# A change to a kernel

A Trainium2 kernel in raw Bass. Each change is traced through the code before it is run; then its result is given, and at the end why.

## The inputs

From the reference program:

~~~python
D_MODEL = 1024
BATCH = 1
SEQ = 512
DEPTH = 1
N_META = 16
CHUNK = 64
N_PAD = CHUNK - N_META
GLA_HEADS = 4
GLA_DK = 128
GLA_DV = 256
GLA_KEY = GLA_HEADS * GLA_DK
GLA_VAL = GLA_HEADS * GLA_DV
GATE_RANK = 16
GATE_TAU = 16.0
SSM_WIDTH = D_MODEL
SSM_GROUP = 16
SSM_GROUPS = SSM_WIDTH // SSM_GROUP
SSM_STATE = 64
D_FF = 4 * D_MODEL
EPS = 1e-6
Q_END = GLA_KEY
K_END = Q_END + GLA_KEY
V_END = K_END + GLA_VAL
R_END = V_END + GLA_VAL
A_END = R_END + GATE_RANK
U_END = A_END + SSM_WIDTH
G1_END = U_END + D_MODEL
IN_WIDTH = G1_END + D_MODEL
N_HEADS = 8
QK_NOPE_DIM = 64
QK_ROPE_DIM = 32
V_HEAD_DIM = 64
Q_LORA_RANK = 384
KV_LORA_RANK = 256
ROPE_BASE = 10000.0
Q_BLOCK = 128
QK_DIM = QK_NOPE_DIM + QK_ROPE_DIM
ATTN_WIDTH = N_HEADS * V_HEAD_DIM
CONV_CHANNELS = 512
CONV_KERNEL = 31
N_GROUPS = 4
EXPERTS_PER_GROUP = 8
TOP_K_IN_GROUP = 2
D_EXPERT = 128
IN_COLS = Q_LORA_RANK + KV_LORA_RANK + QK_ROPE_DIM + 2 * CONV_CHANNELS + 2 * D_MODEL
def setup_inputs(seed=0):
    out = dict(first_inputs(seed))
    for name, value in second_inputs(seed + 1).items():
        if name != "x":
            out[name + "_2"] = value
    return out
def setup_inputs(seed=0):
    import zlib
    import numpy as np
    out = dict(_drawn_inputs(seed))
    spreads = {}
    factors = {'a_re': 8.0,
     'b_re': 3.301,
     'b_im': 3.365,
     'c_re': 3.314,
     'c_im': 3.359,
     'b_glu': 4.515,
     'ada_b_2': 5.447,
     'norm1_g_2': 8.0,
     'norm2_g_2': 8.0,
     'q_norm_g_2': 8.0,
     'w_uq_2': 4.716,
     'kv_norm_g_2': 8.0,
     'conv_b_2': 8.0,
     'conv_ln_g_2': 8.0,
     'conv_ln_b_2': 8.0,
     'router_group_b_2': 8.0,
     'router_expert_b_2': 8.0,
     'final_norm_g_2': 2.754}
    for name, (base, spread) in spreads.items():
        noise = np.random.default_rng([zlib.crc32(name.encode()), seed]).standard_normal(out[name].shape)
        drawn = base * np.exp(spread * noise) if base else spread * noise
        out[name] = __import__('jax').numpy.asarray(drawn.astype(out[name].dtype))
    for name, factor in factors.items():
        out[name] = (out[name] * factor).astype(out[name].dtype)
    return out
~~~

## The kernel

This version passes the check below. Parts that the changes do not touch are left out, as marked.

~~~python
from contextlib import ExitStack
import math
import numpy as np
import concourse.bass as bass
from concourse import mybir
F32 = mybir.dt.float32
I32 = mybir.dt.int32
U32 = mybir.dt.uint32
F32R = mybir.dt.float32r
BF16 = mybir.dt.bfloat16
ALU = mybir.AluOpType
ACT = mybir.ActivationFunctionType
# ... lines 13 to 20 left out
PREP = 1152 + 576
# ... lines 22 to 54 left out
NB = 7
# ... lines 56 to 63 left out
ROW = 1024 + 8
# ... lines 65 to 79 left out
    def sig(self, *names):
        self.n += 1
        for name in names:
            self.table[name] = (self.sem, self.n)
        return self.sem, 1
    def own(self):
        return self.sem, self.n
    def end(self, *name):
        self.table[name] = (self.sem, self.n)
    def wait_ge(self, sem, value):
        if value > self.met.get(sem.name, 0):
            self.g.wait_ge(sem, value)
            self.met[sem.name] = value
class Banks:
    def __init__(self, banks):
        self.banks, self.place = banks, {}
# ... lines 96 to 100 left out
        before = self.tenant.get(i)
# ... lines 102 to 105 left out
    def close(self, *tile):
        self.open.discard(tile)
        i = self.place[tile]
        self.order.remove(i)
        self.order.append(i)
    def at(self, *tile):
        return self.banks[self.place[tile]][:, :]
def program(nc, W, wmoe, mcst, vecs, cst, xT, wal, wgu, bc, rw, posr, posc, xslot, yslot, prep, bbar, ushuf, yshuf, out):
    ctx = ExitStack()
    with ctx:
        MUL, ADD, SUB, MAX = ALU.mult, ALU.add, ALU.subtract, ALU.max
        def semaphore(name):
            return ctx.enter_context(nc.semaphore(name))
        pe_done, act_done, dve_done, pool_done = [semaphore(n) for n in ("pe_done", "act_done", "dve_done", "pool_done")]
        ring_landed = [semaphore(f"ring_landed{i}") for i in range(RING)]
        slot_landed = [semaphore(f"slot_landed{i}") for i in range(RING + 3)]
        block_landed = [semaphore(f"block_landed{i}") for i in range(2)]
        back_landed = [semaphore(f"back_landed{i}") for i in range(4)]
        x_landed = [semaphore(f"x_landed{i}") for i in range(4)]
# ... lines 125 to 130 stand in the diff
        us_landed = [semaphore(f"us_landed{i}") for i in range(2)]
        yb_landed = [semaphore(f"yb_landed{i}") for i in range(2)]
        bbar_stored, bbar_landed, own_landed = [semaphore(n) for n in ("bbar_stored", "bbar_landed", "own_landed")]
        iota_landed = semaphore("iota_landed")
        (vecs_landed, cst_landed, wal_landed, wgu_landed, bc_landed, pos_landed, route_landed, slots_cleared,
         rows_scattered, y_stored, out_stored) = [semaphore(n) for n in (
             "vecs_landed", "cst_landed", "wal_landed", "wgu_landed", "bc_landed", "pos_landed", "route_landed",
             "slots_cleared", "rows_scattered", "y_stored", "out_stored")]
# ... lines 139 to 141 left out
        def at(*name):
            if not counted:
                return values.get(name, (pe_done, 0))
            return values[name]
# ... lines 146 to 149 left out
        banks = Banks([ctx.enter_context(nc.psum_tensor(f"bank{i}", [128, 512], F32)) for i in range(8)])
# ... lines 151 to 157 left out
        def tile(name, at_, *dims, dt=F32):
            n = math.prod(dims)
            a = nc.alloc_sbuf_tensor_at(name, [128, n], dt, offset=base + 4 * at_)[:, :]
            if len(dims) == 2:
                a = a.rearrange("p (a b) -> p a b", b=dims[1])
            if len(dims) == 3:
                a = a.rearrange("p (a b c) -> p a b c", b=dims[1], c=dims[2])
            return a
# ... lines 166 to 168 left out
        def con(name):
            o, n = COFF[name]
            return ct[:, o:o + n]
        ident, ones, eps = con("ident"), con("ones"), con("eps")
# ... lines 173 to 178 left out
        zt = tile("zeros", 36376, ROW)
# ... lines 180 to 187 left out
        BC, EB, EA = tile("bc", 27600, 4, 512), tile("phasors", 33808, 9, 2, 32), tile("phasors8", 34384, 9, 2, 32)
        tP = tile("products_early", 29712, 1152)
# ... lines 190 to 195 stand in the diff
        BZ, BZ2 = BZ2[:, 0:1024].rearrange("p (q k m) -> p q k m", q=4, k=2), BZ2.rearrange("p (q x) -> p q x", q=4)
# ... lines 197 to 202 left out
        PK = [tile(f"weights_out{z}", 33808 + PREP * z, PREP) for z in range(2)]
        SZ = tile("mixed", 15552, 8, 512)
        sgz = [tile(f"sig_zs{z}", o, 512) for z, o in enumerate((19648, 34384, 36896, 36384))]
# ... lines 206 to 208 left out
        X, nrm, Z = tile("x", 4096, 8, 512), tile("norm_tmp", 8192, 4, 512), tile("z", 10240, 8, 512)
        rs, rs2 = nrm[:, 3, :], tile("ffn_scale", 36872, 512)
# ... lines 211 to 228 left out
        PB = [[tile(f"probs{z}{m}", o, 512) for m, o in enumerate(oo)]
              for z, oo in enumerate(((14336, 14848, 15360, 15872), (16384, 21112, 22648, 23160)))]
# ... lines 231 to 235 left out
        LT, L, HT = tile("logits_t", 10688, 512), tile("logits", 11200, 4, 36), tile("h_tokens", 11344, 4, ROW)
# ... lines 237 to 242 stand in the diff
        w3 = [tile(f"parts{z}", 22344 + 4096 * z, 2, 2048, dt=F32R) for z in range(2)]
        YS, PD = tile("block_out", 6160, 2, 512), tile("hidden", 7184, 2, 512)
        TH, TL = tile("hidden_high", 8208, 2, 256, dt=F32R), tile("hidden_low", 8720, 2, 256, dt=F32R)
        NS, NP, NG = RING + 3, 4, NB * 12
# ... lines 247 to 258 left out
        SET_OF = {c: (n, k) for n, cc in enumerate(SETS) for k, c in enumerate(cc)}
        def chunks(a):
            return a.rearrange("p (c t) -> p c t", t=64)
        def prepared(a, at_=0):
            d = a[:, 0:1152].rearrange("p (k x) -> p k x", k=2)
            e = a[:, 1152:PREP].rearrange("p (k q c) -> p k q c", k=2, q=4)
            return [d[:, k, :].rearrange("p (q j h) -> p q j h", q=4, j=9) for k in range(2)], e
        def by_token(k):
# ... lines 267 to 269 left out
        def b16(a):
            return a.unsqueeze(2).to_broadcast([128, 32, 16])
        def bc_(a, n):
            return a.unsqueeze(2).to_broadcast([128, 4, n])
        RO = {}
        _at = 0
# ... lines 276 to 282 stand in the diff
                _a = _a.rearrange("p (a b) -> p a b", b=_dims[1])
            if len(_dims) == 3:
                _a = _a.rearrange("p (a b c) -> p a b c", b=_dims[1], c=_dims[2])
            RO[_name] = _a
        LG, LE = L[:, :, 0:4], L[:, :, 4:36].rearrange("p m (g e) -> p m e g", g=4)
        ogf = RO["og"].rearrange("p m g -> p (m g)")
        def indexed(c):
            return bass.IndirectOffsetOnAxis(ap=IX[:, c:c + 1].bitcast(U32), axis=0)
        def tensor(g):
            p = Tally(g, pe_done, values)
            banks.begin()
            def fresh(*tile_):
                b, before = banks.take(*tile_)
                if before:
                    p.wait_ge(*at("free", *before))
                return b
            def mm(o, l, r, first, last_):
                return g.matmul(o, l, r, start=first, stop=last_, skip_group_check=True)
# ... lines 301 to 740 left out
            mm(b[:, 0:16], MCT[:, 0:128], ogf, True, True)
            mm(b[:, 16:32], ones, ogf, True, True).then_inc(*p.sig(("ranks",)))
# ... lines 743 to 750 left out
            def pick_block():
                p.wait_ge(*at("slot_hot"))
                p.wait_ge(*at("ht_out", 3))
                for hf in range(2):
                    b = fresh("xt", 0, hf)
                    for k in range(4):
                        for m in range(4):
                            c = slice(512 * hf + 128 * k, 512 * hf + 128 * k + 128)
# ... lines 759 to 764 stand in the diff
                    t = mm(b[:, 0:8], OH[:, m, :], HT[:, m, 1024:ROW], m == 0, m == 3)
                t.then_inc(*p.sig(("shares",)))
                banks.close("shares")
            def turn_block(n):
                for hf in range(2):
                    b = fresh("xt", n, hf)
                    p.wait_ge(block_landed[n % 2], 16 * ((n + 1) // 2))
                    for k in range(4):
                        t = g.transpose(b[:, 128 * k:128 * k + 128], XS[:, n % 2, 512 * hf + 128 * k:512 * hf + 128 * k + 128], ident)
# ... lines 774 to 794 left out
            def down(n, pr):
# ... lines 796 to 802 left out
                for hf in range(2):
                    b = banks.at("y", n, hf)
                    cols = slice(512 * hf, 512 * hf + 512)
# ... lines 806 to 812 left out
            for n in range(NB):
                for pr in range(4):
# ... lines 815 to 820 left out
                    if pr == 2 and n < NB - 1:
# ... lines 822 to 827 stand in the diff
                a.wait_ge(*landed(n))
                if ORDER[n] > 1:
                    a.wait_ge(*at("used", SPL[ORDER[n] - 2]))
                g.activation(wst[:, side(n), 0, :], ringt[:, n % RING, :], ACT.Copy).then_inc(*a.sig(("high", n)))
            def next_high(name, i):
                k = ORDER[UNIT[name, i]] + 1
                if k < len(SPL):
                    high(SPL[k])
            def copies(name, i, per, cuts, out_of, scale=None):
                for j in range(per * i, per * i + per):
                    for c in range(cuts):
                        a.wait_ge(*at(name, j, c))
                        b, o = banks.at(name, j, c), out_of(j, c)
                        if scale is None:
                            g.activation(o, b[:, 0:o.shape[1]], ACT.Copy).then_inc(*a.sig(("free", name, j, c), (name + "_out", j, c)))
                        else:
                            g.activation(o, b[:, 0:o.shape[1]], ACT.Copy, scale=scale).then_inc(*a.sig(("free", name, j, c), (name + "_out", j, c)))
# ... lines 845 to 852 left out
            def root_table():
                g.activation(small[:, 40:41], eps, ACT.Sqrt).then_inc(*a.sig())
            high(0)
            a.wait_ge(vecs_landed, 16)
            for k in range(8):
                a.wait_ge(x_landed[k // 2], 16)
                g.activation(xgh[:, k, :], HT0[:, k, :], ACT.Copy, scale=vec("g_mix_pre")[:, k:k + 1]).then_inc(*a.sig(("xg_high", k)))
# ... lines 860 to 863 left out
            root_table()
# ... lines 865 to 868 left out
            next_high("k", 1)
            a.wait_ge(*at("ms", "meta"))
            g.activation(rst[:, 0:16], banks.at("ms")[:, 16:32], ACT.Copy).then_inc(*a.sig(("free", "ms")))
            a.wait_ge(*at("ms", "scale"))
            g.activation(rst[:, 16:NT], banks.at("ms", "scale"), ACT.Copy).then_inc(*a.sig(("free", "ms", "scale"), ("rst",)))
            for k in range(8):
                a.wait_ge(*at("xn_value", k))
                g.activation(xnh[:, k, :], HT0[:, k, :], ACT.Copy).then_inc(*a.sig(("xn_high", k)))
            a.wait_ge(wal_landed, 16)
# ... lines 878 to 883 stand in the diff
            g.activation(rho8, mag, ACT.Exp, scale=8.0).then_inc(*a.sig(("rho8",)))
            g.activation(mag, mag, ACT.Exp).then_inc(*a.sig())
            g.activation(si, q1, ACT.Sin).then_inc(*a.sig())
# ... lines 887 to 893 stand in the diff
                    o = VV[:, m, 512 * half:512 * half + 512] if m < 4 else VM[0:16, 512 * half:512 * half + 512]
                    b = banks.at("v", half, m)
                    a.wait_ge(*at("v", half, m))
                    g.activation(o, b if m < 4 else b[0:16, :], ACT.Copy).then_inc(*a.sig(("free", "v", half, m), ("v_out", half, m)))
            v_out(0)
            for h in range(4):
                for z, (lo, hi) in enumerate(HALVES):
                    a.wait_ge(*at("gate", h, z))
                    g.activation(e1[:, h, lo:hi], banks.at("gate", h, z)[:, 0:hi - lo], ACT.Abs, bias=bg[:, h:h + 1]).then_inc(*a.sig(("gate_abs", h, z)))
            next_high("v", 2)
# ... lines 904 to 909 left out
            next_high("v", 3)
            v_out(1)
            def decays(h):
# ... lines 913 to 919 left out
                a.wait_ge(*at("out_decay", h))
# ... lines 921 to 926 stand in the diff
                for j in (2 * i, 2 * i + 1):
                    for c in range(2):
                        a.wait_ge(*at("u", j, c))
                        o = U[:, j, :, 33 * c:33 * c + 33].rearrange("p s c -> p c s")
                        g.activation(o, in_chunks(banks.at("u", j, c)[:, 0:264]), ACT.Copy).then_inc(*a.sig(("free", "u", j, c), ("u_out", j, c)))
                    a.wait_ge(*a.own())
                    g.dma_start(ushuf[j].rearrange("s p c -> p s c"), U[:, j, :, :]).then_inc(u_stored, 16)
            def gate_r(i):
                for j in (2 * i, 2 * i + 1):
# ... lines 936 to 943 left out
                    g.activation(rt[2 * z + 1], b, ACT.Copy).then_inc(*a.sig(("free", "r", j, 0), ("r_out", j)))
# ... lines 945 to 957 left out
            for h in range(4):
# ... lines 959 to 962 left out
                g.activation(kst, banks.at("kst", h).rearrange("p (a m) -> p a m", a=4), ACT.Copy).then_inc(*a.sig(("free", "kst", h)))
                a.wait_ge(*at("ksm", h))
                g.activation(ksm[0:16, :], banks.at("ksm", h)[0:16, 0:128], ACT.Copy).then_inc(*a.sig(("free", "ksm", h), ("k_meta", h)))
# ... lines 966 to 980 left out
            def spread(cb):
# ... lines 982 to 986 left out
                for k in range(2):
                    for e in range(2):
                        r = slice(64 * e, 64 * e + 64)
                        x = BB[r, k, 64 * cb:64 * cb + 64].rearrange("p (q h) -> p q h", q=4)
                        g.activation(BZ2[r, :, 128 * k + e:128 * k + e + 121:8], x, ACT.Copy, scale=1.0 - 2 * k).then_inc(*a.sig(("b_spread", cb)))
# ... lines 992 to 1293 left out
            def tokens(name, o, m):
                for hf in range(2):
                    a.wait_ge(*at(name, m, hf))
                    g.activation(o[:, m, 512 * hf:512 * hf + 512], banks.at(name, m, hf), ACT.Copy).then_inc(
# ... lines 1298 to 1306 left out
            g.activation(RO["eg"], RO["eg"], ACT.Exp).then_inc(*a.sig())
            g.activation(RO["exx"], RO["exx"], ACT.Exp).then_inc(*a.sig(("exps",)))
# ... lines 1309 to 1311 left out
            def part(c):
# ... lines 1313 to 1322 left out
                g.activation(parts[y][:, 0, :], slots[c % NS], ACT.Copy).then_inc(*a.sig(("part_high", c)))
            def turn_block(n):
                z = n % 2
                for hf in range(2):
# ... lines 1327 to 1329 left out
                    g.activation(XH[z][:, 4 * hf:4 * hf + 4, :], banks.at("xt", n, hf).rearrange("p (k m) -> p k m", k=4), ACT.Copy).then_inc(
                        *a.sig(("xt_high", n, hf)))
            def turn_hidden(n, pr):
# ... lines 1333 to 1335 left out
                g.activation(TH[:, pr % 2, :], banks.at("th", n, pr)[:, 0:256], ACT.Copy).then_inc(*a.sig(("th_high", n, pr)))
# ... lines 1337 to 1348 left out
            part(0)
# ... lines 1350 to 1355 stand in the diff
                    before = (n, pr - 1) if pr else (n - 1, 3)
# ... lines 1357 to 1361 left out
                        parts_for(PLACE[before[0], "dn", before[1]])
# ... lines 1363 to 1368 stand in the diff
                g.activation(XTK[:, m, :], HT[:, m, 0:1024], ACT.Square, accum_out=c).then_inc(*a.sig())
                a.wait_ge(*a.own())
                g.activation(c, c, ACT.Sqrt, scale=1.0 / 1024, bias=eps).then_inc(*a.sig(("y_root", m)))
        def low(t, g, n):
# ... lines 1373 to 1378 stand in the diff
                k = ORDER[UNIT[name, i]] + 1
                if k < len(SPL) and SPL[k] not in POOL_LOW:
                    low(v, g, SPL[k])
# ... lines 1382 to 1392 left out
            def k_out(j):
                for c, (lo, hi) in enumerate(HALVES):
# ... lines 1395 to 1398 left out
            for k in range(8):
                v.wait_ge(*at("xg_high", k))
                g.scalar_tensor_tensor(out=xgl[:, k, :], in0=HT0[:, k, :], scalar=vec("g_mix_pre")[:, k:k + 1], in1=xgh[:, k, :].bitcast(F32),
                                       op0=MUL, op1=SUB).then_inc(*v.sig(("xg", k)))
# ... lines 1403 to 1413 left out
            for k in range(9):
# ... lines 1415 to 1417 left out
                if k % 2:
                    v.wait_ge(*at("xn_high", k - 1))
                    g.tensor_tensor(xnl[:, k - 1, :], HT0[:, k - 1, :], xnh[:, k - 1, :].bitcast(F32), SUB).then_inc(*v.sig(("xn", k - 1)))
# ... lines 1421 to 1424 left out
            g.tensor_tensor(wall, walt, walh.bitcast(F32), SUB).then_inc(*v.sig(("wal",)))
            def alow_out():
                for h, (lo, hi) in enumerate(HALVES):
                    v.wait_ge(*at("alow", h))
                    g.tensor_copy(alow[0:16, lo:hi], banks.at("alow", h)[0:16, 0:hi - lo]).then_inc(*v.sig(("free", "alow", h), ("a_low",)))
# ... lines 1430 to 1440 left out
            def product(o, x, y):
# ... lines 1442 to 1449 left out
                g.tensor_tensor(o[:, :, 0, :], t[0], t[1], SUB).then_inc(*v.sig())
# ... lines 1451 to 1462 left out
            def phasors(x):
# ... lines 1464 to 1484 stand in the diff
                pw = [PW[:, :, k, gs].rearrange("p j g -> p g j").unsqueeze(3).to_broadcast([128, 4, 9, 16]) for k in range(2)]
                c_r, c_i = [x[:, gs, :].unsqueeze(2).to_broadcast([128, 4, 9, 16]) for x in (cr, ci)]
                t = [tD[:, k, :].rearrange("p (g j h) -> p g j h", g=4, j=9) for k in range(2)]
                if cb == 0:
                    v.wait_ge(bc_landed, 16)
                if cb > 1:
                    v.wait_ge(weights_stored[z], 16 * (cb // 2))
                for k, (x, y, op) in enumerate(((0, 1, SUB), (1, 0, ADD))):
                    v.wait_ge(*v.own())
                    g.tensor_tensor(t[0], pw[x], c_r, MUL).then_inc(*v.sig())
                    g.tensor_tensor(t[1], pw[y], c_i, MUL).then_inc(*v.sig())
                    v.wait_ge(*v.own())
                    g.tensor_tensor(WO[z][:, k, :], tD[:, 0, :], tD[:, 1, :], op).then_inc(*v.sig(("weights_out", cb)))
# ... lines 1498 to 1500 left out
            g.tensor_tensor(th, ai, dt_, MUL).then_inc(*v.sig())
# ... lines 1502 to 1507 stand in the diff
            g.memset(PW[:, 0, 1, :], 0.0).then_inc(*v.sig())
            for x in (EB, EA):
# ... lines 1510 to 1514 left out
            g.tensor_copy(EA[:, 1, 0, :], co).then_inc(*v.sig())
# ... lines 1516 to 1552 stand in the diff
                v.wait_ge(*at("log_gate", h))
                if h > 1:
# ... lines 1555 to 1559 left out
                g.tensor_tensor_scan(cs, con("reset"), cs, 0.0, MUL, ADD).then_inc(*v.sig())
                v.wait_ge(*v.own())
                cx = chunks(cs[:, 16:NT])
                g.tensor_tensor(chunks(ex0), cx, cx[:, :, 32:33].to_broadcast([128, 8, 64]), SUB).then_inc(*v.sig(("in_decay", h)))
                g.tensor_tensor(chunks(ex1[:, 16:NT]), cx[:, :, 63:64].to_broadcast([128, 8, 64]), cx, SUB).then_inc(*v.sig())
                g.tensor_tensor(ex1[:, 0:16], cs[:, 15:16].to_broadcast([128, 16]), cs[:, 0:16], SUB).then_inc(*v.sig(("out_decay", h)))
# ... lines 1566 to 1581 left out
                    g.scalar_tensor_tensor(out=O[:, j, :], in0=O[:, j, :], scalar=vec("gla_norm_g")[:, j:j + 1], in1=QK[:, 2 * z + 1, :],
                                           op0=MUL, op1=MUL).then_inc(*v.sig(("head", h, dv)))
# ... lines 1584 to 1589 stand in the diff
            g.tensor_scalar(zr, lr, -1.0, None, ADD).then_inc(*v.sig())
# ... lines 1591 to 1607 left out
            g.tensor_tensor(q1, q1, q2, SUB).then_inc(*v.sig())
# ... lines 1609 to 1616 left out
            g.tensor_tensor(ta, ta, tb, SUB).then_inc(*v.sig())
# ... lines 1618 to 1626 left out
            next_low("u", 0)
            weights_out(5)
            for h in range(4):
# ... lines 1630 to 1634 left out
                for m in range(4):
                    c = slice(128 * m, 128 * m + 128)
                    g.copy_predicated(SC[:, z, c], con("tril").bitcast(I32), banks.at("scores", h)[:, c]).then_inc(
                        *v.sig(("free", "scores", h), ("masked", h)))
                if h < 3:
                    next_low("u", h + 1)
                else:
# ... lines 1642 to 1648 stand in the diff
                    v.wait_ge(*at("add", h, n))
# ... lines 1650 to 1658 left out
                if h == 0:
                    weights_out(6)
# ... lines 1661 to 1691 left out
            def scan(cb):
# ... lines 1693 to 1700 left out
                g.tensor_tensor(t[2], s[0], e[:, 1], MUL).then_inc(*v.sig(("free", "sx", cb, 0)))
                v.wait_ge(*at("sx", cb, 1))
                g.tensor_tensor(t[1], s[1], e[:, 1], MUL).then_inc(*v.sig())
                g.tensor_tensor(t[3], s[1], e[:, 0], MUL).then_inc(*v.sig(("free", "sx", cb, 1)))
                v.wait_ge(*v.own())
                g.tensor_tensor(Zs[:, 0, :], tr[:, 0, :], tr[:, 1, :], ADD).then_inc(*v.sig())
                g.tensor_tensor(Zs[:, 1, :], tr[:, 2, :], tr[:, 3, :], SUB).then_inc(*v.sig())
# ... lines 1708 to 1731 left out
            def y_out(cb):
# ... lines 1733 to 1813 left out
            def residual(name, after, gain, then=None):
# ... lines 1815 to 2078 left out
            def first_max(oh_, x, m, n, rev, *name):
                v.wait_ge(*v.own())
                g.tensor_tensor(oh_, x, bc_(m, n), ALU.is_equal).then_inc(*v.sig())
                v.wait_ge(*v.own())
                g.tensor_tensor(oh_, oh_, rev.unsqueeze(1).to_broadcast([128, 4, n]), MUL).then_inc(*v.sig())
                v.wait_ge(*v.own())
                g.tensor_reduce(RO["km"], oh_, AX, MAX).then_inc(*v.sig())
                v.wait_ge(*v.own())
                g.tensor_tensor(oh_, oh_, bc_(RO["km"], n), ALU.is_equal).then_inc(*v.sig(*name))
            og_, eg, es, es2, exx = RO["og"], RO["eg"], RO["es"], RO["es2"], RO["exx"]
            o1, o2, wn, rk, nb, s4, bgr, ixf = [RO[n] for n in ("o1", "o2", "wn", "rk", "nb", "s4", "bgr", "ixf")]
            v.wait_ge(*v.own())
            g.tensor_reduce(RO["gm"], LG, AX, MAX).then_inc(*v.sig())
            v.wait_ge(*v.own())
            g.tensor_tensor(eg, LG, bc_(RO["gm"], 4), SUB).then_inc(*v.sig())
# ... lines 2094 to 2113 left out
            g.tensor_scalar(bgr, blk, s4[:, 1:2], None, ALU.is_ge).then_inc(*v.sig())
            for q in (2, 3):
                v.wait_ge(*v.own())
                g.scalar_tensor_tensor(out=bgr, in0=blk, scalar=s4[:, q:q + 1], in1=bgr, op0=ALU.is_ge, op1=ADD).then_inc(*v.sig())
            v.wait_ge(*v.own())
            g.tensor_tensor(ixf, bgr.unsqueeze(2).to_broadcast([128, NB, 12]), mult.unsqueeze(1).to_broadcast([128, NB, 12]), MUL).then_inc(*v.sig())
            v.wait_ge(*v.own())
            g.tensor_tensor(ixf, ixf, off.unsqueeze(1).to_broadcast([128, NB, 12]), ADD).then_inc(*v.sig())
            v.wait_ge(*v.own())
            g.tensor_copy(IX[:, 4:4 + NB * 12], ixf.rearrange("p b u -> p (b u)")).then_inc(*v.sig(("weight_rows",)))
            g.tensor_scalar(RO["s128"], s4, 128.0, None, MUL).then_inc(*v.sig())
            v.wait_ge(*v.own())
            g.tensor_tensor(rk[:, 0:4, :], rk[:, 0:4, :], RO["s128"].unsqueeze(1).to_broadcast([128, 4, 4]), ADD).then_inc(*v.sig())
# ... lines 2127 to 2129 left out
            g.tensor_reduce(RO["sl"], rk[:, 0:4, :], AX, ADD).then_inc(*v.sig())
            v.wait_ge(*v.own())
            g.tensor_copy(IX[:, 0:4], RO["sl"]).then_inc(*v.sig(("token_rows",)))
# ... lines 2133 to 2138 stand in the diff
            v.wait_ge(*v.own())
            g.tensor_reduce(RO["m1"], es, AX, MAX).then_inc(*v.sig())
            v.wait_ge(*v.own())
            g.tensor_tensor(exx, es, bc_(RO["m1"], 8), SUB).then_inc(*v.sig(("exp_in",)))
            first_max(o1, es, RO["m1"], 8, con("rev8"))
# ... lines 2144 to 2146 left out
            g.tensor_reduce(RO["m2"], es2, AX, MAX).then_inc(*v.sig())
            first_max(o2, es2, RO["m2"], 8, con("rev8"))
# ... lines 2149 to 2153 left out
            g.tensor_reduce(RO["sg"], eg, AX, ADD).then_inc(*v.sig())
            v.wait_ge(*v.own())
            g.reciprocal(RO["gv"], RO["sg"]).then_inc(*v.sig())
            g.tensor_reduce(RO["sw"], wn, AX, ADD).then_inc(*v.sig())
            v.wait_ge(*v.own())
            g.reciprocal(RO["sw"], RO["sw"]).then_inc(*v.sig())
            v.wait_ge(*v.own())
            g.tensor_tensor(RO["sw"], RO["sw"], RO["gv"], MUL).then_inc(*v.sig())
            v.wait_ge(*v.own())
# ... lines 2163 to 2168 stand in the diff
                v.wait_ge(*at("part_high", c))
                g.tensor_tensor(parts[y][:, 1, :], slots[c % NS], parts[y][:, 0, :].bitcast(F32), SUB).then_inc(*v.sig(("part", c)))
            def turn_block(n):
                z = n % 2
                for hf in range(2):
                    v.wait_ge(*at("xt_high", n, hf))
                    k = slice(4 * hf, 4 * hf + 4)
                    b = banks.at("xt", n, hf).rearrange("p (k m) -> p k m", k=4)
                    g.tensor_tensor(XL[z][:, k, :], b, XH[z][:, k, :].bitcast(F32), SUB).then_inc(*v.sig(("free", "xt", n, hf), ("xt_split", n, hf)))
            def turn_hidden(n, pr):
                z = pr % 2
                v.wait_ge(*at("th_high", n, pr))
                g.tensor_tensor(TL[:, z, :], banks.at("th", n, pr)[:, 0:256], TH[:, z, :].bitcast(F32), SUB).then_inc(
                    *v.sig(("free", "th", n, pr), ("th_split", n, pr)))
            def hidden(n, pr):
# ... lines 2184 to 2186 left out
                c = XS[:, z, 1024 + 2 * pr:1026 + 2 * pr].unsqueeze(2).to_broadcast([128, 2, 128])
# ... lines 2188 to 2190 left out
                g.tensor_tensor(d[:, 0], d[:, 0], gu[:, :, 1, :], MUL).then_inc(*v.sig(("free", "gu", n, pr)))
                v.wait_ge(*v.own())
                g.tensor_tensor(d[:, 0], d[:, 0], c, MUL).then_inc(*v.sig(("hidden", n, pr)))
            def block_out(n):
                for hf in range(2):
                    v.wait_ge(*at("y", n, hf))
                    v.wait_ge(*at("rows_out", 0))
# ... lines 2198 to 2204 stand in the diff
                    part(upto[0])
# ... lines 2206 to 2213 left out
            for n in range(NB):
                for pr in range(4):
# ... lines 2216 to 2225 left out
                    if pr == 2 and n < NB - 1:
                        turn_block(n + 1)
            turn_hidden(NB - 1, 3)
            block_out(NB - 1)
            v.wait_ge(*at("rows_out", 1))
            def finish(m):
                y = HT[:, m, 0:1024]
                v.wait_ge(*at("y_root", m))
                g.reciprocal(ss[:, 4 + m:5 + m], ss[:, m:m + 1]).then_inc(*v.sig())
# ... lines 2235 to 2243 stand in the diff
        def gpsimd(g):
            q = Tally(g, pool_done, values)
            def next_low(name, i):
                k = ORDER[UNIT[name, i]] + 1
                if k < len(SPL) and SPL[k] in POOL_LOW:
                    q.wait_ge(*q.own())
                    low(q, g, SPL[k])
# ... lines 2251 to 2259 left out
            for k in (1, 3, 5, 7):
                q.wait_ge(*at("xn_high", k))
                q.wait_ge(*q.own())
# ... lines 2263 to 2283 stand in the diff
            q.wait_ge(*at("parameters"))
# ... lines 2285 to 2296 left out
            next_low("r", 3)
            gate_r(3)
            for i in range(4):
                next_low("zg", i)
            next_low("zs", 0)
            def residual(name):
# ... lines 2303 to 2308 left out
            for k in (1, 3, 5, 7):
                q.wait_ge(*at("h2_shifted", k))
                q.wait_ge(*q.own())
                g.tensor_tensor(hl2[:, k, :], mt[:, k, :], hh2[:, k, :].bitcast(F32), SUB).then_inc(*q.sig(("h2_split", k)))
# ... lines 2313 to 2322 left out
            g.tensor_copy(KH[64:96, :, :], kpe[64:96, :].unsqueeze(1).to_broadcast([32, 8, 512])).then_inc(*q.sig(("kpe_ready",)))
            next_low("uq", 1)
            for c in range(4):
                q.wait_ge(*at("conv_sig", c))
                q.wait_ge(*q.own())
                g.tensor_tensor(CO[:, c, :], CO[:, c, :], nrm[:, c % 2, :], MUL).then_inc(*q.sig(("conv_silu", c)))
# ... lines 2329 to 2340 left out
                gather(c)
# ... lines 2342 to 2348 stand in the diff
            q.wait_ge(*at("end", "routing", "act"))
# ... lines 2350 to 2359 stand in the diff
                if n >= RING:
# ... lines 2361 to 2374 left out
            load(RING)
# ... lines 2376 to 2381 stand in the diff
            s.wait_ge(*at("end", "gla", "act"))
# ... lines 2383 to 2385 left out
            def load_prepared(cb):
# ... lines 2387 to 2389 left out
                g.dma_start(PK[cb % 2], prep[cb]).then_inc(prep_landed[cb % 2], 16)
# ... lines 2391 to 2429 left out
            g.dma_start(iota, mcst[:, MC:MC + 128]).then_inc(iota_landed, 16)
# ... lines 2431 to 2438 left out
            load_block(1)
# ... lines 2440 to 2445 stand in the diff
                s.wait_ge(*at("out", "rows", m))
                g.dma_start(out[128 * m:128 * m + 128, :], HT[:, m, 0:1024]).then_inc(out_stored, 16)
# ... lines 2448 to 2482 left out
    own = p[:, None] % 8 == np.arange(8)[None, :]
# ... lines 2484 to 2539 left out
def kernel(**inputs):
# ... lines 2541 to 2544 left out
    args = {k: nc.dram_tensor(f"in_{k}", v.shape, mybir.dt.from_np(v.dtype), kind="ExternalInput").ap()
            for k, v in arrays.items()}
    args["xslot"] = nc.dram_tensor("xslot", (128 * NB, ROW), F32, kind="Internal").ap()
    args["yslot"] = nc.dram_tensor("yslot", (128 * NB, 1024), F32, kind="Internal").ap()
    args["prep"] = nc.dram_tensor("prep", (8, 128, PREP), F32, kind="Internal").ap()
    args["ushuf"] = nc.dram_tensor("ushuf", (8, 8, 128, 66), F32, kind="Internal").ap()
    args["yshuf"] = nc.dram_tensor("yshuf", (8, 8, 128, 64), F32, kind="Internal").ap()
    args["bbar"] = nc.dram_tensor("bbar", (128, 1024), F32, kind="Internal").ap()
    args["out"] = nc.dram_tensor("out_y", (512, 1024), F32, kind="ExternalOutput").ap()
# ... lines 2554 to 2556 left out
~~~

## The check

Each version is built for the chip and then run in the instruction-level simulator with its race detector on. The run must end, and the outputs must be finite and agree with the reference within bounds. A version can fail by a data race, a semaphore race, a deadlock, NaN or inf, wrong values, a read of memory that it has not written, or a refusal by the build. The simulator fills memory that was never written with NaN and refuses most reads of bytes that still belong to an earlier tile. The race detector takes semaphore waits and drains, with what follows from them, as order. Queue order serves between TensorE's matmuls and transposes, except in the row-tile case below; on another engine it does not order a compute instruction's write after an earlier compute instruction's read, whatever the distance. It also counts as data races, when nothing orders them, two engines on one PSUM bank and 32-partition quadrant, reads included; two matmuls from different row tiles of one tiling mode into one bank and quadrant; and two Pool instructions in which different Q7 cores both read or both write the same 16 partitions, the cores being counted from each operand's start partition. A wait on an engine's compute instruction covers its earlier compute instructions. Most reads of SBUF or PSUM bytes last written under another tensor's name are refused, padding included.

## Change 1, to the kernel above

~~~diff
--- before.py
+++ after.py
@@ -125,6 +125,7 @@
         res_landed = [semaphore(f"res_landed{i}") for i in range(2)]
         weights_stored = [semaphore(f"weights_out_stored{i}") for i in range(2)]
         turn_stored = [semaphore(f"turns_stored{i}") for i in range(2)]
+        late_stored = semaphore("late_turns_stored")
         ya_stored = [semaphore(f"ya_stored{i}") for i in range(2)]
         u_stored = semaphore("u_stored")
         prep_landed = [semaphore(f"prep_landed{i}") for i in range(2)]
@@ -190,6 +191,7 @@
         tE, tD, tB = [tP[:, 0:n].rearrange("p (k x) -> p k x", k=k) for n, k in ((1152, 4), (1152, 2), (1024, 2))]
         WO = [tile(f"weights_out_early{z}", 30864 + 1152 * z, 2, 576) for z in range(2)]
         TU = [tile(f"turns_early{z}", 34960 + 576 * z, 2, 288) for z in range(2)]
+        tU, TV = tile("products_pool", 25488, 4, 288), tile("turns_pool", 26640, 2, 288)
         own = tile("own_group", 4744, 8)
         BB, KT, RHO = tile("bbar_in", 0, 2, 512), tile("toeplitz", 1024, 8, 128), tile("moduli", 4224, 2, 4, 65)
         BZ2 = tile("b_spread", 13920, 4 * 258)
@@ -237,6 +239,7 @@
         RT, IX = tile("routing", 15472, 640), tile("indices", 16112, NB * 12 + 4).bitcast(I32)
         XTK, ROWS, dg = tile("x_tokens", 16200, 4, 1024), tile("rows", 20296, 2, 1024), tile("diag", 27768, 16, 128)
         iota, OH = tile("iota", 36688, 128), tile("slot_one_hot", 36816, 4, 128)
+        OHL, OHT = nrm[:, 3, :].rearrange("p (m s) -> p m s", m=4), con("reset")[:, 0:512]
         XS = tile("block", 0, 2, ROW)
         XH = [tile(f"block_high{z}", 2064 + 1024 * z, 8, 128, dt=F32R) for z in range(2)]
         XL = [tile(f"block_low{z}", 4112 + 1024 * z, 8, 128, dt=F32R) for z in range(2)]
@@ -276,7 +279,7 @@
         for _name, _dims in (("gm", (4,)), ("km", (4,)), ("sg", (4,)), ("gv", (4,)), ("m1", (4,)), ("m2", (4,)), ("sw", (4,)),
                              ("og", (4, 4)), ("eg", (4, 4)), ("es", (4, 8)), ("es2", (4, 8)), ("exx", (4, 8)), ("o1", (4, 8)),
                              ("o2", (4, 8)), ("wn", (4, 8)), ("tmp4", (4, 8, 4)), ("rk", (8, 4)), ("nb", (4,)), ("s4", (4,)),
-                             ("s128", (4,)), ("bgr", (NB,)), ("sl", (4,)), ("ixf", (NB, 12))):
+                             ("s128", (4,)), ("bgr", (NB,)), ("sl", (4,)), ("sll", (4,)), ("ixf", (NB, 12))):
             _a = RT[:, _at:_at + math.prod(_dims)]
             _at += math.prod(_dims)
             if len(_dims) == 2:
@@ -759,6 +762,12 @@
                             t = mm(b[:, 128 * k:128 * k + 128], HT[:, m, c], OH[:, m, :], k == 0 and m == 0, k == 3 and m == 3)
                     t.then_inc(*p.sig(("xt", 0, hf)))
                     banks.close("xt", 0, hf)
+                b = fresh("last_hot")
+                p.wait_ge(*at("last_hot"))
+                for m in range(4):
+                    t = g.transpose(b[:, 128 * m:128 * m + 128], OHL[:, m, :], ident)
+                t.then_inc(*p.sig(("last_turned",)))
+                banks.close("last_hot")
                 b = fresh("shares")
                 p.wait_ge(*at("token_weights"))
                 for m in range(4):
@@ -822,6 +831,13 @@
                         turn_block(n + 1)
             turn_hidden(NB - 1, 3)
             down(NB - 1, 3)
+            p.wait_ge(*at("hot_turned"))
+            for m in range(4):
+                for hf in range(2):
+                    b = fresh("by_token", m, hf)
+                    p.wait_ge(*at("last_y", hf))
+                    mm(b, OHT[:, 128 * m:128 * m + 128], YS[:, hf, :], True, True).then_inc(*p.sig(("by_token", m, hf)))
+                    banks.close("by_token", m, hf)
         def scalar(g):
             a = Tally(g, act_done, values)
             def high(n):
@@ -878,6 +894,7 @@
             g.activation(walh, walt, ACT.Copy).then_inc(*a.sig(("wal_high",)))
             a.wait_ge(vecs_landed, 16)
             g.activation(dt_, ls, ACT.Exp).then_inc(*a.sig(("dt",)))
+            next_high("v", 0)
             a.wait_ge(*at("xn", 6))
             a.wait_ge(*at("xn", 7))
             a.wait_ge(*at("ssm_angle"))
@@ -887,7 +904,6 @@
             g.activation(co, q1, ACT.Abs).then_inc(*a.sig(("ssm_abs",)))
             a.wait_ge(*at("ssm_cos"))
             g.activation(co, co, ACT.Sin).then_inc(*a.sig(("ssm_sin",)))
-            next_high("v", 0)
             next_high("v", 1)
             def v_out(half):
                 for m in range(5):
@@ -921,6 +937,8 @@
                 g.activation(ex1, ex1, ACT.Exp, scale=sc).then_inc(*a.sig())
                 g.activation(dc[:, z, 1:9], chunks(cs[:, 16:NT])[:, :, 63], ACT.Exp, scale=sc).then_inc(*a.sig(("decayed", h)))
             def u_out(i):
+                if i == 0:
+                    a.wait_ge(late_stored, 64)
                 if i == 2:
                     a.wait_ge(bbar_stored, 16)
                     a.wait_ge(*at("weights_out", 7))
@@ -1350,6 +1368,8 @@
             part(1)
             upto[0] = 2
             turn_block(0)
+            a.wait_ge(*at("last_turned"))
+            g.activation(OHT, banks.at("last_hot"), ACT.Copy).then_inc(*a.sig(("free", "last_hot"), ("hot_turned",)))
             for n in range(NB):
                 for pr in range(4):
                     parts_for(PLACE[n, "ex", 2 * pr])
@@ -1363,6 +1383,7 @@
                     if pr == 2 and n < NB - 1:
                         turn_block(n + 1)
             turn_hidden(NB - 1, 3)
+            root_table()
             for m in range(4):
                 c = ss[:, m:m + 1]
                 a.wait_ge(*at("y_added", m))
@@ -1373,6 +1394,18 @@
             t.wait_ge(*at("high", n))
             hi = wst[:, side(n), 0, :].bitcast(F32)
             g.tensor_tensor(wst[:, side(n), 1, :], ringt[:, n % RING, :], hi, SUB).then_inc(*t.sig(("low", n), ("released", n)))
+        def turns(t, g, scratch, o, cb):
+            gs = slice(4 * cb, 4 * cb + 4)
+            xa = [EA[:, :, k, gs].rearrange("p a q -> p q a").unsqueeze(3).to_broadcast([128, 4, 9, 8]) for k in range(2)]
+            xb = [EB[:, 0:8, k, gs].rearrange("p b q -> p q b").unsqueeze(2).to_broadcast([128, 4, 9, 8]) for k in range(2)]
+            x = [scratch[:, k, :].rearrange("p (q a b) -> p q a b", q=4, a=9) for k in range(4)]
+            o = [o[:, k, :].rearrange("p (q a b) -> p q a b", q=4, a=9) for k in range(2)]
+            t.wait_ge(*t.own())
+            for n, (i, j) in enumerate(((0, 0), (1, 1), (0, 1), (1, 0))):
+                g.tensor_tensor(x[n], xa[i], xb[j], MUL).then_inc(*t.sig())
+            t.wait_ge(*t.own())
+            g.tensor_tensor(o[0], x[0], x[1], SUB).then_inc(*t.sig())
+            g.tensor_tensor(o[1], x[2], x[3], ADD).then_inc(*t.sig(("turns", cb)))
         def vector(g):
             v = Tally(g, dve_done, values)
             def next_low(name, i):
@@ -1464,21 +1497,6 @@
                 product(x[:, 2:3], x[:, 1:2], x[:, 1:2])
                 product(x[:, 3:5], x[:, 1:3], x[:, 2:3].to_broadcast([128, 2, 2, 32]))
                 product(x[:, 5:9], x[:, 1:5], x[:, 4:5].to_broadcast([128, 4, 2, 32]))
-            def turns(cb):
-                z = cb % 2
-                if cb > 1:
-                    v.wait_ge(turn_stored[z], 16 * (cb // 2))
-                gs = slice(4 * cb, 4 * cb + 4)
-                xa = [EA[:, :, k, gs].rearrange("p a q -> p q a").unsqueeze(3).to_broadcast([128, 4, 9, 8]) for k in range(2)]
-                xb = [EB[:, 0:8, k, gs].rearrange("p b q -> p q b").unsqueeze(2).to_broadcast([128, 4, 9, 8]) for k in range(2)]
-                t = [tE[:, k, :].rearrange("p (q a b) -> p q a b", q=4, a=9) for k in range(4)]
-                v.wait_ge(*v.own())
-                for n, (i, j) in enumerate(((0, 0), (1, 1), (0, 1), (1, 0))):
-                    g.tensor_tensor(t[n], xa[i], xb[j], MUL).then_inc(*v.sig())
-                v.wait_ge(*v.own())
-                o = [TU[z][:, k, :].rearrange("p (q a b) -> p q a b", q=4, a=9) for k in range(2)]
-                g.tensor_tensor(o[0], t[0], t[1], SUB).then_inc(*v.sig())
-                g.tensor_tensor(o[1], t[2], t[3], ADD).then_inc(*v.sig(("turns", cb)))
             def weights_out(cb):
                 z = cb % 2
                 gs = slice(4 * cb, 4 * cb + 4)
@@ -1502,6 +1520,7 @@
             v.wait_ge(*v.own())
             reduce_angle(q1, th, nn)
             g.tensor_scalar(q1, q1, PI_IN, -PI_IN, ALU.min, MAX).then_inc(*v.sig(("ssm_angle",)))
+            next_low("v", 0)
             v.wait_ge(*at("ssm_abs"))
             g.tensor_scalar(co, co, -1.0, math.pi / 2, MUL, ADD).then_inc(*v.sig(("ssm_cos",)))
             g.memset(PW[:, 0, 0, :], 1.0).then_inc(*v.sig())
@@ -1516,37 +1535,37 @@
             g.tensor_copy(EA[:, 1, 1, :], si).then_inc(*v.sig())
             v.wait_ge(*v.own())
             phasors(PW)
+            alow_out()
             unit(EA[:, 1])
             product(EA[:, 2:3], EA[:, 1:2], EA[:, 1:2])
             product(EA[:, 3:4], EA[:, 2:3], EA[:, 2:3])
             product(EB[:, 1:2], EA[:, 3:4], EA[:, 3:4])
             unit(EB[:, 1])
+            next_low("v", 1)
             phasors(EB)
             v.wait_ge(*v.own())
             g.tensor_copy(EA[:, 1], EB[:, 8]).then_inc(*v.sig())
             unit(EA[:, 1])
             phasors(EA)
-            next_low("v", 0)
-            for cb in range(4):
-                turns(cb)
-            next_low("v", 1)
-            alow_out()
-            weights_out(0)
-            weights_out(1)
+            v.end("phasors")
             for h in range(4):
                 for z, (lo, hi) in enumerate(HALVES):
                     v.wait_ge(*at("gate_abs", h, z))
                     g.tensor_scalar(LA[:, h, lo:hi], banks.at("gate", h, z)[:, 0:hi - lo], bg[:, h:h + 1], 0.0, ADD, ALU.min).then_inc(
                         *v.sig(("free", "gate", h, z)))
             next_low("v", 2)
-            v.wait_ge(*v.own())
-            weights_out(2)
+            for cb in range(2):
+                turns(v, g, tE, TU[cb], cb)
+            v.wait_ge(*v.own())
             for h in range(4):
                 v.wait_ge(*at("gate_ln", h))
                 g.tensor_tensor(LA[:, h, :], LA[:, h, :], e1[:, h, :], SUB).then_inc(*v.sig(("log_gate", h)))
             next_low("v", 3)
-            for cb in range(4, 8):
-                turns(cb)
+            for cb in range(2, 4):
+                v.wait_ge(turn_stored[cb % 2], 16)
+                turns(v, g, tE, TU[cb % 2], cb)
+            weights_out(0)
+            weights_out(1)
             def decays(h):
                 z = h % 2
                 cs = LA[:, h, :]
@@ -1584,6 +1603,7 @@
             decays(0)
             v.end("la_read")
             next_low("q", 0)
+            weights_out(2)
             weights_out(3)
             next_low("q", 1)
             weights_out(4)
@@ -1642,7 +1662,7 @@
                     next_low("r", 0)
                 if h == 0:
                     for x in range(2):
-                        v.wait_ge(turn_stored[x], 64)
+                        v.wait_ge(turn_stored[x], 32)
                 for c in range(8):
                     n, k = SET_OF[c]
                     b = banks.at("add", h, n)[:, 256 * k:256 * k + 256]
@@ -2133,6 +2153,7 @@
             v.wait_ge(iota_landed, 16)
             for m in range(4):
                 g.tensor_scalar(OH[:, m, :], iota, RO["sl"][:, m:m + 1], None, ALU.is_equal).then_inc(*v.sig(("slot_hot",)))
+            g.tensor_scalar(RO["sll"], RO["sl"], -128.0 * (NB - 1), None, ADD).then_inc(*v.sig())
             g.tensor_tensor(RO["tmp4"], LE, og_.unsqueeze(2).to_broadcast([128, 4, 8, 4]), MUL).then_inc(*v.sig())
             v.wait_ge(*v.own())
             g.tensor_reduce(es, RO["tmp4"], AX, ADD).then_inc(*v.sig())
@@ -2163,6 +2184,8 @@
             g.tensor_tensor(wn, wn, bc_(RO["sw"], 8), MUL).then_inc(*v.sig())
             v.wait_ge(*v.own())
             g.tensor_copy(HT[:, :, 1024:ROW], wn).then_inc(*v.sig(("token_weights",)))
+            for m in range(4):
+                g.tensor_scalar(OHL[:, m, :], iota, RO["sll"][:, m:m + 1], None, ALU.is_equal).then_inc(*v.sig(("last_hot",)))
             v.end("end", "routing", "dve")
             def part(c):
                 y = c % NP
@@ -2198,7 +2221,7 @@
                     if n:
                         v.wait_ge(y_stored, 16 * n)
                     g.tensor_tensor(YS[:, hf, :], banks.at("y", n, hf), ROWS[:, 0, 512 * hf:512 * hf + 512], MUL).then_inc(
-                        *v.sig(("free", "y", n, hf), ("y_out", n)))
+                        *v.sig(("free", "y", n, hf), ("y_out", n), ("last_y", hf)))
             upto = [0]
             def parts_for(c):
                 while upto[0] < min(c + NP, NG):
@@ -2235,9 +2258,11 @@
                 v.wait_ge(*v.own())
                 g.scalar_tensor_tensor(out=y, in0=y, scalar=ss[:, 4 + m:5 + m], in1=ROWS[:, 1, :], op0=MUL, op1=MUL).then_inc(*v.sig(("out", "rows", m)))
             for m in range(4):
-                v.wait_ge(back_landed[m], 16)
-                v.wait_ge(*at("xtk_out", 3))
-                g.tensor_tensor(HT[:, m, 0:1024], HT[:, m, 0:1024], XTK[:, m, :], ADD).then_inc(*v.sig(("y_added", m)))
+                v.wait_ge(*at("residual", m))
+                for hf in range(2):
+                    y = HT[:, m, 512 * hf:512 * hf + 512]
+                    v.wait_ge(*at("by_token", m, hf))
+                    g.tensor_tensor(y, y, banks.at("by_token", m, hf), ADD).then_inc(*v.sig(("free", "by_token", m, hf), ("y_added", m)))
                 if m:
                     finish(m - 1)
             finish(3)
@@ -2263,21 +2288,28 @@
                 g.tensor_tensor(xnl[:, k, :], HT0[:, k, :], xnh[:, k, :].bitcast(F32), SUB).then_inc(*q.sig(("xn", k)))
             q.wait_ge(*q.own())
             g.memset(zt, 0.0).then_inc(*q.sig(("zeros",)))
-            q.wait_ge(slots_cleared, 16 * NB)
+            q.wait_ge(slots_cleared, 16 * (NB + 1))
             def store_turns(cb):
                 q.wait_ge(*at("turns", cb))
                 g.dma_start(prep[cb][:, 1152:PREP], TU[cb % 2].rearrange("p k x -> p (k x)")).then_inc(turn_stored[cb % 2], 16)
+            def late_turns(cb):
+                if cb > 4:
+                    q.wait_ge(late_stored, 16 * (cb - 4))
+                turns(q, g, tU, TV, cb)
+                q.wait_ge(*q.own())
+                g.dma_start(prep[cb][:, 1152:PREP], TV.rearrange("p k x -> p (k x)")).then_inc(late_stored, 16)
             def store_weights(cb):
                 q.wait_ge(*at("weights_out", cb))
                 g.dma_start(prep[cb][:, 0:1152], WO[cb % 2].rearrange("p k x -> p (k x)")).then_inc(weights_stored[cb % 2], 16)
+            q.wait_ge(*at("phasors"))
             for cb in range(4):
+                late_turns(cb + 4)
                 store_turns(cb)
             for cb in range(3):
                 store_weights(cb)
-            for cb in range(4, 8):
-                store_turns(cb)
             for z in range(2):
-                q.wait_ge(turn_stored[z], 64)
+                q.wait_ge(turn_stored[z], 32)
+            q.wait_ge(late_stored, 64)
             g.memset(SC, 0.0).then_inc(*q.sig(("scores_zero",)))
             store_weights(3)
             store_weights(4)
@@ -2342,7 +2374,7 @@
             q.wait_ge(*at("ht_out", 3))
             q.wait_ge(*at("token_rows"))
             q.wait_ge(*at("token_weights"))
-            q.wait_ge(slots_cleared, 16 * NB)
+            q.wait_ge(slots_cleared, 16 * (NB + 1))
             for m in range(4):
                 g.indirect_dma_start(xslot, indexed(m), HT[:, m, :], None).then_inc(rows_scattered, 16)
             q.wait_ge(*at("end", "routing", "pe"))
@@ -2350,10 +2382,14 @@
             q.wait_ge(*at("end", "routing", "dve"))
             for c in range(NS, NG):
                 gather(c)
-            q.wait_ge(y_stored, 16 * NB)
+            q.wait_ge(y_stored, 16 * (NB - 1))
             q.wait_ge(rows_scattered, 64)
             for m in range(4):
                 g.indirect_dma_start(HT[:, m, 0:1024], None, yslot, indexed(m)).then_inc(back_landed[m], 16)
+            q.wait_ge(*at("xtk_out", 3))
+            for m in range(4):
+                q.wait_ge(back_landed[m], 16)
+                g.tensor_tensor(HT[:, m, 0:1024], HT[:, m, 0:1024], XTK[:, m, :], ADD).then_inc(*q.sig(("residual", m)))
         def sync(g):
             s = Tally(g, None, values)
             def load(n):
@@ -2376,6 +2412,7 @@
             s.wait_ge(*at("zeros"))
             for b in range(NB):
                 g.dma_start(xslot[128 * b:128 * b + 128, :], zt).then_inc(slots_cleared, 16)
+            g.dma_start(yslot[128 * (NB - 1):128 * NB, :], zt[:, 0:1024]).then_inc(slots_cleared, 16)
             here = UNIT["r", 1] + RING + 1
             loads(RING + 1, here)
             s.wait_ge(*at("end", "gla", "pe"))
@@ -2440,6 +2477,8 @@
             for n in range(NB):
                 if 0 < n < NB - 1:
                     load_block(n + 1)
+                if n == NB - 1:
+                    break
                 s.wait_ge(*at("y_out", n))
                 g.dma_start(yslot[128 * n:128 * n + 128, :], YS.rearrange("p a m -> p (a m)")).then_inc(y_stored, 16)
             for m in range(4):
~~~

### Trace

1. The hunks in order.
 - New semaphore `late_stored`.
 - `tU` takes 25488..26640 and `TV` 26640..27216.
 - `OHL` is `nrm[:, 3, :]`, 9728..10240. `OHT` is the first 512 columns of the constant `reset`.
 - `sll` joins the routing scratch.
 - PE: four transposes into bank `last_hot`, and eight `by_token` matmuls at the end.
 - ACT: `next_high("v", 0)` earlier, `u_out(0)` waits `late_stored` 64, a copy into `OHT`, one more `root_table()`.
 - `turns` is shared by DVE (cb 0..3) and Pool (cb 4..7). `weights_out(0..2)`, `alow_out` and two `next_low` calls move.
 - `turn_stored` targets go from 64 to 32.
 - DVE builds `sll` and `OHL`, signals `last_y`, and adds `by_token` from PSUM.
 - Pool adds `XTK` to the gathered rows. `slots_cleared` targets become `16 * (NB + 1)` and the `y_stored` target `16 * (NB - 1)`.
 - Sync zeroes the last block of `yslot` and no longer stores block 6.

2. Routing scratch size. Seven 4s are 28; `og`, `eg` give 60; six tiles of 32 give 252; `tmp4` 380; `rk` 412; `nb`, `s4`, `s128` 424; `bgr` 431; `sl` 435; `sll` 439; `ixf` 523. The tile has 640 columns and `IX` starts at 16112, so it fits.

3. Pool late turns. `q.wait_ge(*at("phasors"))` takes the DVE count at `v.end("phasors")`, after `phasors(EA)`, so `EA` and `EB` are complete. Trip cb=4: `t.wait_ge(*t.own())`, four products into `tU`, own wait, two results into `TV`, own wait, DMA adding 16. Trip cb=5: waits `late_stored` 16 before touching `TV`; its own wait also covers the reads of `tU` by trip 4. Trip 7 waits 48, and the total is 64. Only one increment is in flight at each wait, so no count can be met by another DMA. All operands are SBUF with three free dimensions, the shapes DVE used before. Pool touches no PSUM here.

4. DVE turns and the Pool loop. DVE makes turns 0 and 1 with no wait, into `TU[0]` and `TU[1]`. Turn 2 waits `turn_stored[0]` 16, from `store_turns(0)`, which follows `late_turns(4)` and needs only `phasors`. Turn 3 waits `turn_stored[1]` 16 from `store_turns(1)`. Each semaphore ends at 32, which matches both new targets. No cycle between the two: Pool's `store_turns(2)` needs turn 2, and the store that turn 2 waits for is already possible.

5. Does a later overwrite of the phasor bytes race with Pool's reads? DVE waits `turn_stored[x], 32` at head 0 before the state updates. `store_turns(3)` is issued after `late_turns(7)`, which did `q.wait_ge(*q.own())` before its DMA. Hence `turn_stored[1]` at 32 implies Pool's reads of `EA`, `EB` and `tU` are over. The `SC` memset comes after the 32s and after `late_stored` 64. `TV` may still be read by its DMA; ACT waits 64 before the first `U` write. The placement of `U`, and who held 25488..27216 before, are left out.

6. Does `u_out(0)` close a cycle? `late_stored` 64 needs turn 2 on DVE, which needs `gate_ln` and `next_low("v", 3)`. ACT supplies both in the text ahead of `v_out(1)` and `decays`, before the definition of `u_out`. The calls themselves are left out, but the order is forward. `prep[4..7]` are read by sync after `end gla act`, which trails this wait if `u_out(0)` lies in that phase; that line is not printed.

7. Moved `weights_out`. `weights_out(0)` reuses `tP`, but its first operation waits on DVE's own count. `weights_out(2)` waits `weights_stored[0]` 16, from `store_weights(0)`, issued after `store_turns(3)`, which needs turn 3, earlier on DVE. `weights_out(4)` waits 32 from `store_weights(2)`, whose producer is now before `weights_out(3)`. No cycle.

8. Moved highs and lows. ACT now runs `high` for the unit after v0 before the `xn` waits. It needs the unit before v0 to be used by PE; ACT has already signalled all `xn_high`, `wal_high` and `dt`, so neither DVE nor Pool needs a later ACT instruction to finish `xn`. DVE's `next_low("v", 0)` comes after `ssm_angle`, and ACT's high no longer waits for that angle. `alow_out` now precedes `next_low("v", 1)`. It would hang only if PE ran unit v2 before `alow`; PE's order is left out, so this remains a small risk.

9. One-hot of the last block. `sl` is complete through the own wait before `IX`; `sll` subtracts 768; several own waits stand before `OHL` reads it. `OHL[token, slot]` is 1 where the slot lies in block 6. Nearby printed tiles: `TL` ends at 9232, `logits_t` starts at 10688, `Z` at 10240. The bytes are written and read under `norm_tmp`. PE waits `last_hot`, transposes exactly in fp32, and ACT waits `last_turned`, then copies to `OHT[slot, token]`. The last printed readers of `reset` are the DVE scans, which precede `last_hot` and so the ACT write. Other readers would have to be in left-out lines.

10. Bank `last_hot`. It is closed after the transposes and freed by ACT through `("free", "last_hot")`, issued after `turn_block(0)`, which needs only `xt` 0. DVE signals `last_hot` before its own `turn_block(0)`, so no wait circles back.

11. Final product. `last_y` is signalled for each n, and the table keeps the last, n=6. PE's wait is therefore on block 6 for each half. DVE's block 6 waits `y_stored` 96, which equals six stores of 16, so the store of block 5 has read `YS`. Each matmul is 128x128 by 128x512, one bank, start and stop true. Eight banks are freed by DVE after its add. Is 0 times an unused slot NaN? `xslot` was zeroed in all seven blocks, so empty rows carry zero inputs and zero weights, and the result is finite.

12. Reading back. Pool waits `y_stored` 96 and gathers all rows. Rows of block 6 read the zeros written by the new store, covered by `slots_cleared` at 128; seven `xslot` stores plus one are eight times 16, so both printed waits are exact. DVE then adds the block-6 product, so every token receives its expert output once.

13. Residual. Pool waits `xtk_out` and `back_landed[m]`, adds, and signals `residual`. DVE waits `residual` m before adding both halves, each with one PSUM input. `y_added` keeps the second half's count, so ACT's Square sees the whole row. Square writes over `XTK[:, m]`, which Pool read before `residual` m, ordered through DVE.

14. ACT's added `root_table()` writes only `small[:, 40:41]`, as the earlier call does, and later accumulators `ss` wait on the adds. Sync's `break` leaves blocks 0..5 stored, which matches 96.

15. Weighing. No printed line gives a fault. The riskiest new access is Pool's scratch at 25488..27216 against `U`, closed on the later side by `a.wait_ge(late_stored, 64)`; its earlier tenant and PE's `alow` order are the unseen residue. The forecast is that the check passes.

Verdict before the run: it passes the check (chance of passing: 80 in 100).

### Result

The version passed the check. It also gave the right result on a Trainium2 chip.

## Why change 1 passed

A near version deadlocked:

~~~text
DeadlockException: Deadlock detected!
simulate(): machine quiescent with 41 timeline(s) still parked — deadlock:
  core 0 I-10292: parked on SemWait { wait: SyncWait { sync_type: semaphore, id: 127, ant_name: Some("turns_stored0"), wait_mode: sem_ge_imm, wait_value: Some(64), wait_reg: None }, receive_overhead_ns: 11 }
  core 0 I-1034: parked on SemWait { wait: SyncWait { sync_type: semaphore, id: 102, ant_name: Some("dve_done"), wait_mode: sem_ge_imm, wait_value: Some(266), wait_reg: None }, receive_overhead_ns: 29 }
~~~

From that version to this one:

~~~diff
--- before.py
+++ after.py
@@ -1663,5 +1663,5 @@
                 if h == 0:
                     for x in range(2):
-                        v.wait_ge(turn_stored[x], 64)
+                        v.wait_ge(turn_stored[x], 32)
                 for c in range(8):
                     n, k = SET_OF[c]
~~~

The easiest place to break was the wait in the DVE head loop. `store_turns` now runs only under `for cb in range(4)`, and `TU[cb % 2]` with `turn_stored[cb % 2]` gives semaphore 0 the stores of cb 0 and 2, and semaphore 1 those of cb 1 and 3. Each reaches 2 × 16 = 32. The other four stores count on `late_stored`, up to 64. So `v.wait_ge(turn_stored[x], 32)` is met exactly, as is Pool's own wait at 32.

The near version keeps 64 there. Its message shows one timeline parked on `turns_stored0` with `wait_value: Some(64)`, the first pass of `for x in range(2)`; no increment beyond 32 exists. I-10292 is likely that DVE wait, and I-1034, parked on `dve_done` at 266, likely waits behind it; the message does not name its engine.

At 32 the wait still protects: `store_turns(3)` is issued after `late_turns(7)`, whose results Pool has waited for, so 32 on `turn_stored[1]` also means that Pool's phasor reads are over. The deciding rule, that a wait must not exceed the increments its semaphore can receive, comes from the code's counts; the message confirms it.

The trace in hindsight. The forecast was right. Step 4 decided it: it counted two stores per semaphore, 32, against both new targets, and step 5 showed what 32 implies for Pool's reads. One clause of step 4 is too narrow: `store_turns(0)` needs not only `phasors` but also turn 0, through `q.wait_ge(*at("turns", cb))`; turn 0 is earlier on DVE, so the conclusion holds. Step 5 left the earlier tenant of 25488..27216 and the place of `U` open, step 6 the calls before `u_out(0)`, step 8 the PE order around `alow`, step 9 other readers of `reset`. These rested on left-out lines; the pass settles them for the simulator, with no fault found. The chip run gave the right result, which alone does not prove each ordering.

To carry over. When part of a series of stores moves to a new semaphore, recount what the old one can still reach and check every wait on it, in each engine, against that total. Then check that the lower target still implies the reads which the wait protected.
